# A change to a kernel

A Trainium2 kernel in raw Bass. Each change is traced through the code before it is run; then its result is given, and at the end why.

## The inputs

From the reference program:

~~~python
D_MODEL = 1024
BATCH = 1
SEQ = 512
DEPTH = 2
HEAD_DIM = 64
H_A = D_MODEL // HEAD_DIM
KV_A = 4
G_A = H_A // KV_A
WINDOW_A = 128
BLOCK_A = 128
H_B = D_MODEL // HEAD_DIM
DILATED_GROUPS = ((128, 1), (512, 4), (2048, 16))
N_GROUPS_B = len(DILATED_GROUPS)
BLOCK_B = 64
D_FF = -(-8 * D_MODEL // (3 * 256)) * 256
RMS_EPS = 1e-6
NEG = -1e30
DEPTH_2 = 1
CTX_LEN = 256
GRID_W = 64
H_M = 8
D_HM = 64
W_M = H_M * D_HM
H_R = 8
D_HR = 64
W_R = H_R * D_HR
MIX_W = W_M + W_R
W_LORA = 64
A_LORA = 64
G_LORA = 128
CONV_K = 3
CONV_CH = 2 * W_M + 3 * W_R
SECTION_WIDTHS = (W_M, W_M, W_R, W_R, W_R, W_M, W_M, 4 * H_M, W_LORA, W_LORA, A_LORA, G_LORA)
IN_COLS = sum(SECTION_WIDTHS)
SPLIT_POINTS = tuple(int(v) for v in np.cumsum(SECTION_WIDTHS)[:-1])
CHUNK = 64
N_GROUPS = 4
E_PER_GROUP = 8
N_EXPERTS = N_GROUPS * E_PER_GROUP
TOP_K_IN_GROUP = 2
D_EXPERT = 512
MOE_BLOCK = 256
ALPHA = (2.0 * DEPTH_2) ** 0.25
BETA = (8.0 * DEPTH_2) ** -0.25
DECAY_SCALE = math.exp(-0.5)
def setup_inputs(seed=0):
    out = dict(first_inputs(seed))
    for name, value in second_inputs(seed + 1).items():
        if name != "x":
            out[name + "_2"] = value
    return out
def setup_inputs(seed=0):
    import zlib
    import numpy as np
    out = dict(_drawn_inputs(seed))
    spreads = {}
    factors = {'norm_mix': 3.337,
     'sink_a': 21.344,
     'ctx_2': 3.955,
     'c_ctx_2': 3.542,
     'm_bias_i_2': 14.157,
     'm_bias_f_2': 2.698,
     'm_norm_w_2': 4.641,
     'r_kk_2': 138.409,
     'r_ka_2': 3.158,
     'r_norm_w_2': 4.119,
     'r_norm_b_2': 19.394,
     'ln2_b_2': 2.823,
     'rt_g_b_2': 19.681,
     'rt_e_b_2': 14.563}
    for name, (base, spread) in spreads.items():
        noise = np.random.default_rng([zlib.crc32(name.encode()), seed]).standard_normal(out[name].shape)
        drawn = base * np.exp(spread * noise) if base else spread * noise
        out[name] = jnp.asarray(drawn.astype(out[name].dtype))
    for name, factor in factors.items():
        out[name] = (out[name] * factor).astype(out[name].dtype)
    return out
~~~

## The kernel

This version passes the check below. Parts that the changes do not touch are left out, as marked.

~~~python
# ... lines 1 to 4 stand in the diff
F32 = mybir.dt.float32
F32R = mybir.dt.float32r
U32 = mybir.dt.uint32
FLAG = mybir.dt.bfloat16
ALU = mybir.AluOpType
ACT = mybir.ActivationFunctionType
AX = mybir.AxisListType
P = 128
D = 1024
DC = D // P
T = 512
TT = T // P
DH = 64
# ... lines 18 to 32 left out
class Weights:
# ... lines 34 to 71 left out
    def feed(self, sp, units, ahead=RING, first=0, rounds=0, between=None):
# ... lines 73 to 79 left out
        if between is not None:
# ... lines 81 to 89 left out
        for i in range(max(first, whole * RING), last):
            one(0, i)
def over(eng, count, step, body, least=2):
    whole = count // step if count // step >= least else 0
    if whole:
        with eng.Fori(0, whole) as j:
            for i in range(step):
                body(j, i)
    for i in range(whole * step, count):
        body(0, i)
def product(pe, dst, a, b, start, stop):
    pe.matmul(dst, a[0], b[0], start=start, stop=False)
    pe.matmul(dst, a[0], b[1], start=False, stop=False)
# ... lines 103 to 115 stand in the diff
        self.c, self.x, self.h, self.gain, self.columns, self.fresh = c, x, h, gain, columns, fresh
        self.squares = ctx.enter_context(nc.sbuf_tensor(f"{name}_squares", [P, 2, T], F32)) if fresh else None
    def names(self):
        return self.NAMES + (Squares.NAMES if self.fresh else ())
    def use(self, semaphores):
        n = len(self.NAMES)
        (self.h_hi_ready, self.h_lo_ready, self.summed, self.mean_ready, self.root_ready, self.rstd_ready, self.turned,
         self.columns_ready) = semaphores[:n]
        if self.fresh:
            self.sq = Squares(self.c, self.x, self.squares, semaphores[n:n + 2])
        return semaphores[len(self.names()):]
    def gain_of(self, k):
        return self.c.cols[:, self.gain + k:self.gain + k + 1]
    def scalar(self, act, k):
        if self.fresh:
# ... lines 131 to 135 left out
    def vector(self, dve, between=None):
        c = self.c
        for k in range(DC):
# ... lines 139 to 141 left out
            if k == 6 and not self.fresh:
                self.mean(dve)
        if self.fresh:
# ... lines 145 to 151 left out
        if self.columns and not self.fresh:
# ... lines 153 to 162 left out
    def tensor(self, pe):
        if self.fresh:
# ... lines 165 to 173 left out
class Squares:
    NAMES = ("squared", "added_up")
# ... lines 176 to 189 left out
            dve.tensor_tensor(total, total, self.tmp[:, k % 2, :], ALU.add).then_inc(self.added, 1)
def ffn_stage(nc, c, w, h, x, gain, name, next_gain=None, ahead=1, rows=()):
    with ExitStack() as ctx:
        def sb(n, shape, dt=F32):
            return ctx.enter_context(nc.sbuf_tensor(f"{name}_{n}", shape, dt))
        hidden = sb("hidden_hi", [P, FC, T], F32R), sb("hidden_lo", [P, FC, T], F32R)
        silu, whole = sb("silu", [P, 2, T]), sb("whole", [P, 2, T])
        normed, squares_of = Normed(ctx, nc, c, x, h, gain, name), sb("squares", [P, 2, T])
        zsum = sb("zsum", [P, T]) if next_gain is not None else None
        squares, added_up, gated, up_ready, z_added, sums_done, *rest = c.semaphores(
            name, ("squared", "added_up", "gated", "up_ready", "z_added", "sums_done") + normed.names() + ("gate_done", "silu_ready", "whole_ready", "hidden_hi_ready",
                   "hidden_ready", "down_done", "added"))
        sq = Squares(c, x, squares_of, (squares, added_up))
# ... lines 203 to 209 stand in the diff
                    rows_stored = nc.alloc_semaphore("rows_stored")
                    def store_rows():
                        for to, of in rows:
                            sp.dma_start(to, of, allow_slow_non_contiguous=True).then_inc(rows_stored, 16)
                    w.feed(sp, units, rounds=2, between=store_rows)
                    sp.wait_ge(rows_stored, 16 * len(rows))
                else:
                    w.feed(sp, units)
            @block.gpsimd
            def _(pool):
                over(pool, units - w.split + ahead, RING, lambda j, i: w.write_lo(pool, j, w.split + i))
            @block.tensor
            def _(pe):
# ... lines 223 to 255 left out
                if next_gain is not None:
# ... lines 257 to 282 left out
            def _(dve):
# ... lines 284 to 296 left out
                for m_ in range(DC):
# ... lines 298 to 302 left out
                    if next_gain is not None:
# ... lines 304 to 315 left out
class ContextNorm:
    NAMES = ("ctx_summed", "ctx_mean_ready", "ctx_centered", "ctx_squared", "ctx_square_summed", "ctx_var_ready", "ctx_root_ready",
             "ctx_rstd_ready", "ctx_scaled", "ctx_placed", "ctx_hi_ready", "ctx_lo_ready", "ctx_stored")
    def __init__(self, c, src, parts, rows, scale, shift, kept):
        self.c, self.src, self.parts, self.rows, self.scale, self.shift, self.kept = c, src, parts, rows, scale, shift, kept
# ... lines 321 to 367 left out
            act.activation(self.src[:, k, :], self.src[:, k, :], ACT.Identity, bias=self.shift(k), scale=self.scale(k)).then_inc(self.placed, 1)
            if k >= 1:
                self.high(act, k - 1)
        self.high(act, DC - 1)
    def high(self, act, k):
        act.wait_ge(self.placed, k + 1)
        act.copy(self.parts[0][:, k, :], self.src[:, k, :]).then_inc(self.hi_ready, 1)
def out_stage(nc, c, w, o, parts, x, name, kept=None, context=None):
    BANKS = 7 if context else 8
    with ExitStack() as ctx:
        chunk_done, added, o_hi_ready, o_ready, x_back, squared, added_up, *more = c.semaphores(
            name, ("chunk_done", "added", "o_hi_ready", "o_ready", "x_back", "squared", "added_up") + (ContextNorm.NAMES if context else ()))
        sq = Squares(c, x, ctx.enter_context(nc.sbuf_tensor(f"{name}_squares", [P, 2, T], F32)), (squared, added_up))
# ... lines 381 to 387 stand in the diff
                    sp.wait_ge(o_ready, DC)
                    sp.dma_start(x[:, :, :], kept).then_inc(x_back, 16)
                if context:
                    w.feed(sp, U_OUT - 1)
                    context.store(sp)
                    w.feed(sp, U_OUT, first=U_OUT - 1)
                    sp.wait_ge(context.stored, 32)
                else:
                    w.feed(sp, U_OUT)
            @block.gpsimd
            def _(pool):
                for n in range(w.split, U_OUT):
                    w.write_lo(pool, 0, n)
# ... lines 401 to 437 left out
            def _(dve):
# ... lines 439 to 443 left out
                if kept is not None:
# ... lines 445 to 454 left out
                        dve.wait_ge(w.lo_ready, w.split_at(w.at + U_OUT))
                        w.write_lo(dve, 0, U_OUT)
                    if context and m_ == 3:
                        context.scale_rows(dve)
                    if context and m_ == 4:
                        context.low(dve)
                sq.add(dve, DC - 1)
    w.end(U_OUT, 1)
def project_a_stage(nc, c, w, h, x, x_of, ident, gain, q, k_, v, scale, constants):
    KVC = 2
    bank = c.bank
    with ExitStack() as ctx:
        normed = Normed(ctx, nc, c, x, h, gain, "proj_a", columns=1, fresh=True)
# ... lines 468 to 474 stand in the diff
                    sp.dma_start(x[:, k, :], x_of[:, k, :]).then_inc(c.x_loaded[k], 16)
                w.load(sp, 1)
                sp.dma_start(c.ident[:, :], ident).then_inc(c.ident_loaded, 16)
                for n in range(2, RING):
                    w.load(sp, n)
                sp.dma_start(scale[0], scale[1]).then_inc(scale_loaded, 16)
                for to, of in constants:
                    sp.dma_start(to, of).then_inc(constants_loaded, 16)
                w.feed(sp, U_QKV_A)
                sp.wait_ge(constants_loaded, 16 * len(constants))
            @block.gpsimd
            def _(pool):
                for n in range(2, U_QKV_A):
# ... lines 488 to 554 left out
class Modulation:
    NAMES = ("cleared", "spread_ready", "pick_ready", "rows_turned", "strips_added", "mod_ready", "mod1_ready")
    def __init__(self, ctx, nc, c, w, cond, bias, mod, mod1):
        def sb(n, shape):
            return ctx.enter_context(nc.sbuf_tensor(f"ada_{n}", shape, F32))
# ... lines 560 to 562 left out
        self.spread, self.pick, self.rows = sb("spread", [P, DC, ADA_WIDE]), sb("pick", [P, ADA_WIDE]), sb("rows", [P, self.n_out * P])
    def use(self, semaphores):
        self.cleared, self.spread_ready, self.pick_ready, self.rows_turned, self.strips_added, self.mod_ready, self.mod1_ready = semaphores
# ... lines 566 to 583 left out
        rows = self.rows[:, :].rearrange("p (m q i) -> p q m i", q=ADA_TILES, i=ADA_WIDE)
# ... lines 585 to 603 left out
def attention_stage(nc, c, w, items, name, sink, project=None, modulation=None):
# ... lines 605 to 610 left out
    with ExitStack() as ctx:
        def sb(n, shape):
            return ctx.enter_context(nc.sbuf_tensor(f"{name}_{n}", shape, F32))
# ... lines 614 to 636 left out
        def PT_parts(i, half):
            at, parts = 0, []
            for place in PT(i, half):
                wide = min(place.shape[-1], items[i].keys - at)
                parts.append((place, at, wide))
                at += wide
            return parts
        def chunks_after(i):
            if not project or i >= N:
                return []
            pair, j = i // in_pair + 1, i % in_pair
            at = [n for n in range(per) if n * in_pair // per == j]
            return [(pair, n) for n in at] if pair < pairs else []
# ... lines 650 to 656 stand in the diff
                    w.feed(sp, project.units)
            if modulation:
                @block.sync
                def _(sp):
                    w.feed(sp, U_ADA)
            if project:
                @block.gpsimd
                def _(pool):
                    for n in range(w.split, project.units):
                        w.write_lo(pool, 0, n)
            @block.tensor
            def _(pe):
                def pair_chunk(pair, j, ks=range(DC)):
# ... lines 670 to 736 left out
            def _(dve):
                def scale_of(i):
                    dve.wait_ge(prob_ready, 2 * i + 2)
                    if sink is not None:
# ... lines 741 to 743 left out
                    src = den if sink is None else total
# ... lines 745 to 757 left out
                for i in range(N + LAG + 1):
                    if i < N:
# ... lines 760 to 768 left out
                        if sink is not None:
# ... lines 770 to 796 left out
            def _(act):
# ... lines 798 to 805 left out
                for i in range(N + LAG):
                    if i < N:
# ... lines 808 to 812 left out
                        if sink is not None:
# ... lines 814 to 836 left out
        rows = [slice(half * DH, (half + 1) * DH) for half in range(2)]
# ... lines 838 to 854 left out
        rows = [slice(half * DH, (half + 1) * DH) for half in range(2)]
# ... lines 856 to 881 left out
        src, dst, rstd = self.bank_of(pair, j), self.qk[pair % 2][:, j, :], self.c.rstd[:, :]
        if j != 1:
            src, rstd = (v.rearrange("p (i r) -> p r i", r=4) for v in (src, rstd))
            dst = dst.rearrange("p (r i) -> p r i", r=4)
        if j % 2 == 0:
            eng.scalar_tensor_tensor(out=dst, in0=src, scalar=self.scale[:, pair:pair + 1], in1=rstd, op0=ALU.mult, op1=ALU.mult).then_inc(copied, 1)
        else:
            eng.tensor_tensor(dst, src, rstd, ALU.mult).then_inc(copied, 1)
def values_b_stage(nc, c, w, h, x, gain, v, dist, constants):
    with ExitStack() as ctx:
        normed = Normed(ctx, nc, c, x, h, gain, "v_b", columns=2)
        whole_dist = ctx.enter_context(nc.sbuf_tensor("whole_dist", [P, TT, WIDE_B], F32))
        copied_act, copied_dve, dist_loaded, dist_ready, constants_loaded = normed.use(c.semaphores(
# ... lines 895 to 901 stand in the diff
                for to, of in constants:
                    sp.dma_start(to, of).then_inc(constants_loaded, 16)
                w.feed(sp, U_V_B)
                sp.wait_ge(constants_loaded, 16 * len(constants))
            @block.gpsimd
            def _(pool):
                for n in range(w.split, U_V_B + 1):
                    w.write_lo(pool, 0, n)
            @block.tensor
            def _(pe):
                normed.tensor(pe)
                for n in range(6):
                    g = n // 2
# ... lines 915 to 983 left out
class Entry:
    NAMES = ("zeroed", "mean_ready", "floor_ready", "power_ready", "power_root_ready", "x_scale_ready", "centered", "squared", "square_summed", "power_turned",
# ... lines 986 to 996 left out
        for to, of in self.loads:
# ... lines 998 to 1092 left out
        g.bm, g.rows = self.b, (self.low, self.reset, self.m)
    def use(self, semaphores):
        (self.dve_step, self.neg_ready, self.exp_ready, self.ln_ready, self.pre_ready, self.post_ready, self.turned, self.cleared) = semaphores
# ... lines 1096 to 1166 left out
def project_in_stage(nc, c, w, h, u, pads, entry, gates, constants):
# ... lines 1168 to 1173 left out
    gates.use(rest[len(Entry.NAMES):])
    ends = [n % 2 == 1 or n + 1 == len(items) for n in range(len(items))]
    def latent_only(m):
        return m // MC in (0, 2)
    taps = [8 if latent_only(m) else 10 for m in range(CONV_CHUNKS)]
    def convolved_by(m):
        return sum(taps[:m + 1])
    def complete(eng, n):
        if ends[n]:
            eng.wait_ge(w.used, w.at + n // 2 + 1)
        else:
            eng.wait_ge(chunk_done, sum(not e for e in ends[:n + 1]))
    def lat(n):
# ... lines 1187 to 1193 stand in the diff
            entry.store(sp)
            w.feed(sp, U_IN, 0)
            entry.finish(sp)
            sp.wait_ge(w.used, w.at + U_IN_COLUMNS)
            for to, of in constants:
                sp.dma_start(to, of).then_inc(constants_loaded, 16)
            sp.wait_ge(constants_loaded, 16 * len(constants))
        @block.gpsimd
        def _(pool):
            entry.gpsimd(pool)
            for part in (u.li, u.lf):
                pool.memset(part[:, :], 0.0).then_inc(blank, 1)
            pool.wait_ge(entry.stored, 16)
# ... lines 1207 to 1212 left out
            def block(n, unit, k, dst, toks):
                b = (n % 2 * DC + k) * P
                return product(pe, dst, [part[:, b:b + P] for part in unit], [part[k][:, toks] for part in h], k == 0, k == DC - 1)
# ... lines 1216 to 1253 left out
        def _(act):
# ... lines 1255 to 1262 left out
            for n, (kind, m) in enumerate(items):
# ... lines 1264 to 1266 left out
                if kind == "conv":
# ... lines 1268 to 1270 left out
                    middle = c.cols[:, COLS["conv"] + 4 * CONV_CHUNKS + m:COLS["conv"] + 4 * CONV_CHUNKS + m + 1]
# ... lines 1272 to 1304 left out
        def _(dve):
            entry.vector(dve, w)
            following = 2
            for n, (kind, m) in enumerate(items):
# ... lines 1309 to 1318 left out
                def weight(dy, dx):
                    col = COLS["conv"] + (3 * dy + dx) * CONV_CHUNKS + m
# ... lines 1321 to 1342 left out
                    gates.rates(dve)
                if m == GATES_AT + 5:
                    gates.scan_forward(dve)
                if m == GATES_AT + 6:
                    gates.scan_backward(dve)
                if m == GATES_AT + 7:
                    gates.edges(dve)
                if m == GATES_AT + 8:
                    gates.finish(dve)
            w.write_lo(dve, 0, U_IN - 1)
            dve.wait_ge(w.used, w.at + U_IN)
            for t in range(3, TAT):
                dve.tensor_copy(u.v1[:, t, :, 0:DH], VALUE_BANKS[t].rearrange("p (h e) -> p h e", e=DH)).then_inc(v_copied_dve, 1)
# ... lines 1356 to 1362 stand in the diff
                sp.dma_start(to, of).then_inc(constants_loaded, 16)
            sp.wait_ge(constants_loaded, 16 * len(constants))
        @block.tensor
        def _(pe):
            for d in range(2):
                for mm in range(MC):
                    n = d * MC + mm
                    if n >= 2:
                        pe.wait_ge(spread_copied, n - 1)
                    pe.matmul(c.wide[n % 2][:, 0:T], u.pair[:, n, :], g.inter[:, CTX:TA], start=True, stop=True)
                    end = 0 if d else P - 1
                    pe.matmul(c.wide[n % 2][:, T:T + TAT], u.pair[:, n, :], g.inter[:, end:TA:P],
                              start=True, stop=True).then_inc(spread, 1)
# ... lines 1376 to 1386 left out
def mlstm_stage(nc, c, u, g, hsum):
    with ExitStack() as ctx:
        def sb(n, shape):
            return ctx.enter_context(nc.sbuf_tensor(f"ml_{n}", shape, F32))
# ... lines 1391 to 1393 left out
        small = sb("small", [P, 3, 2, 4])
        SB = 3
        sq = nc.alloc_sbuf_tensor_at("ml_key_squares", [P, SB, TA], F32, offset=c.ring_at + 4 * 26 * P)
        key_norm = u.key_norm
        (k_turned, k_copied, kw_ready, gain_done, state_step, bm_spread, masked, exp_ready, qk_done, sc_ready, out_done,
         den_step, h_ready, h_added, sq_ready, square_summed, safe_ready) = c.semaphores("ml", (
             "k_turned", "k_copied", "kw_ready", "gain_done", "state_step", "bm_spread", "masked", "exp_ready", "qk_done",
             "sc_ready", "out_done", "den_step", "h_ready", "h_added", "sq_ready", "square_summed", "safe_ready"))
        steps = [(d, p, ORDER[d][p]) for p in range(TAT) for d in range(2)]
        groups = [(n, d, t, q) for n, (d, p, t) in enumerate(steps) if t >= 2 for q in range(2)]
        first_of = {}
        for i, (n, *_ ) in enumerate(groups):
            first_of.setdefault(n, i)
# ... lines 1407 to 1413 stand in the diff
                    if t >= 2:
                        pe.wait_ge(k_copied, t - 1)
                    for m in range(MC):
                        mm = pe.matmul(c.bank[t % 2][:, m * P:(m + 1) * P], u.conv[:, MC + m, t * P:(t + 1) * P], c.ident[:, :],
                                       start=True, stop=True)
                    mm.then_inc(k_turned, 1)
                def scores(n):
                    d, p, t = steps[n]
                    i = first_of[n]
                    if i >= 2:
                        pe.wait_ge(masked, 4 * i)
                        pe.wait_ge(sc_ready, i)
                    for q in range(2):
# ... lines 1427 to 1476 left out
            def _(act):
# ... lines 1478 to 1480 left out
                for m in range(MC):
                    if m >= SB:
                        act.wait_ge(square_summed, m - SB + 1)
                    act.activation(sq[:, m % SB, :], u.conv[:, 3 * MC + m, :], ACT.Square,
                                   scale=c.cols[:, COLS["r_kk"] + m:COLS["r_kk"] + m + 1]).then_inc(sq_ready, 1)
# ... lines 1486 to 1491 left out
            def _(dve):
# ... lines 1493 to 1518 left out
                for n, (d, p, t) in enumerate(steps):
# ... lines 1520 to 1534 left out
                    if following is not None:
# ... lines 1536 to 1566 left out
def rwkv_prepare_stage(nc, c, u, r, f, rates_of, mask_loads, ident, begun):
    N = 2 * MC
    RB = 2
    with ExitStack() as ctx:
        def sb(n, shape):
            return ctx.enter_context(nc.sbuf_tensor(f"rp_{n}", shape, F32))
# ... lines 1573 to 1588 left out
         edges_ready, exp_ready, m_done, masks_loaded, one_ka_ready, gain_step, edge_ready, gain_ready, lw_ready, blank_ready) = c.semaphores("rp", (
             "z_done", "sg_ready", "kap_ready", "a_done", "a_ready", "grown_ready",
             "rn_ready", "heads_ready", "spread", "kh_ready", "kmod_ready", "rk_ready", "minus_ready", "bonus_done", "bonus_ready", "g_done",
             "g_ready", "turned", "v_copied", "rates_loaded", "summed", "edges_ready", "exp_ready", "m_done",
             "masks_loaded", "one_ka_ready", "gain_step", "edge_ready", "gain_ready", "lw_ready", "blank_ready"))
        col = lambda name, m: c.cols[:, COLS[name] + m:COLS[name] + m + 1]
        rr, kk, rv = (u.conv[:, n * MC:(n + 1) * MC, :] for n in (2, 3, 4))
        order = [(m, d) for m in range(MC) for d in range(2)]
        weights1, since = rates[:, 0:DM], rates[:, DM:].rearrange("p (d t) -> p d t", d=2)
        own, other = (slice(1, P + 1), slice(0, P)), (slice(0, P), slice(1, P + 1))
        def tiles(x):
            return x.rearrange("p (j t) -> p j t", t=P)
        def halves(x):
# ... lines 1602 to 1608 stand in the diff
                for to, of in mask_loads:
                    sp.dma_start(to, of).then_inc(masks_loaded, 16)
                sp.wait_ge(blank_ready, RB)
                for i, (m, d) in enumerate(order):
                    sp.wait_ge(m_done, i + 1)
                    first = ORDER[d][0]
                    if i == 1:
                        sp.wait_ge(g_done, MC)
                    sp.dma_start(f.first[d][:, m, :, :], out[:, d, first, :, :]).then_inc(f.first_here[d], 16)
                    if first > 0:
                        sp.dma_start(f.scratch[d, 0:first, :, m].rearrange("t p a x -> p t a x"), out[:, d, 0:first, :, :]).then_inc(f.stored[d], 16)
                    sp.dma_start(f.scratch[d, first + 1:TAT, :, m].rearrange("t p a x -> p t a x"), out[:, d, first + 1:TAT, :, :]).then_inc(f.stored[d], 16)
                sp.wait_ge(masks_loaded, 16 * len(mask_loads))
# ... lines 1622 to 1792 left out
            def _(dve):
# ... lines 1794 to 1812 left out
                dve.tensor_scalar(one_ka[:, :], c.cols[:, COLS["r_ka"]:COLS["r_ka"] + MC], -1.0, 1.0, ALU.mult, ALU.add).then_inc(one_ka_ready, 1)
# ... lines 1814 to 1841 left out
def rwkv_stage(nc, c, r, f, masks, hsum, mixed, mo, room):
    with ExitStack() as ctx:
        def sb(n, shape, dt=F32):
            return ctx.enter_context(nc.sbuf_tensor(f"rw_{n}", shape, dt))
# ... lines 1846 to 1864 left out
        fresh = c.semaphores("rw", [f"{n}{d}" for n in names for d in both] + ["norm_step", "var_ready", "root_ready", "normed", "turned", "mixed",
                                                                               "x_taken", "root_inverted"])
        loaded = fresh[0:2], fresh[2:4]
        (au_done, filled, x_started, pair_done, pair_masked, xt_started, q_done, q_ready, xx_done, x_ready,
         tm_done, tm_copied, base_done, base_ready, u_first_done, u_first_moved, base_rest_done, base_rest_ready, u_done, u_ready, y_done, y_added, gain_done, s2_ready,
         s_ready, baseT_done, baseT_ready) = [fresh[n:n + 2] for n in range(4, 2 * len(names), 2)]
        norm_step, var_ready, root_ready, normed, turned, mixed_ready, x_taken, root_inverted = fresh[2 * len(names):]
# ... lines 1872 to 1874 left out
        half = [slice(0, DH), slice(DH, P)]
        LAST = LEVELS - 2
        def tile(p, d):
            return ORDER[d][p]
        def filled_by(p, d):
            return 2 * p + 2 * d
        def step_no(p, k, g):
            return 2 * (LAST * p + k - 1) + g
        def group(g):
            return slice(4 * g, 4 * g + 4)
        def earlier_x(p, k, d, g):
            return SLOTS * ((LAST - 1) * p + k - 1) + 2 * g + d
        def source(d):
# ... lines 1888 to 1894 stand in the diff
                    for d in (1, 0):
                        if p >= 3:
                            sp.wait_ge(gain_done[d], p - 1 - d)
                        if p == 1:
                            sp.wait_ge(f.stored[d], 16 * MC * (1 + (ORDER[d][0] > 0)))
                        sp.dma_start(F(p, d)[:, :, :, :], f.scratch[d, tile(p, d)]).then_inc(loaded[p % 2][d], 16)
            @block.gpsimd
            def _(pool):
                def fill(p, d):
                    if p >= 2:
                        pool.wait_ge(u_done[d], p - 1)
                    for y in (X, XT):
                        pool.tensor_copy(y[d][:, p % 2, :, :], masks.ident[:, :].unsqueeze(1).broadcast_to([P, NH, DH])).then_inc(filled[d], 1)
# ... lines 1908 to 2146 left out
            def _(dve):
# ... lines 2148 to 2227 left out
                def mix_hidden(m):
                    dve.wait_ge(turned, MC)
                    dve.scalar_tensor_tensor(out=mixed[:, m, :], in0=side[m // 2][m % 2], scalar=c.cols[:, COLS["m_norm_w"] + m:COLS["m_norm_w"] + m + 1],
# ... lines 2231 to 2335 left out
class HeadNorm:
    NAMES = ("hn_heads_ready", "hn_summed", "hn_centered", "hn_squared", "hn_square_summed", "hn_var_ready", "hn_root_ready", "hn_rstd_ready",
             "hn_gain_ready", "hn_spread", "hn_shift_ready", "hn_scaled", "hn_gained", "hn_mixed_ready", "x_back")
    def __init__(self, ctx, nc, c, mixed, g, bonus):
        self.c, self.g, self.bonus = c, g, bonus
        self.y = [mixed[:, MC + m, :] for m in range(MC)]
        self.sq, self.gain = (ctx.enter_context(nc.sbuf_tensor(f"hn_{n}", [P, MC, T], F32)) for n in ("sq", "gain"))
# ... lines 2343 to 2349 left out
    def col(self, name, m):
        return self.c.cols[:, COLS[name] + m:COLS[name] + m + 1]
# ... lines 2352 to 2402 left out
class RowNorm:
    NAMES = ("norm_step", "measured", "root_ready")
# ... lines 2405 to 2427 left out
def route_stage(nc, c, w, o, x, kept, g, bonus, rows, hT, consts, loads, route, tokens, tail_loads, tail_loaded, tail_rows, pair_rows, out, places):
    NR = E_GROUPS + EXPERTS
    rt, rt_bias, iota, earlier, pairs = consts
    with ExitStack() as ctx:
        def sb(n, shape, dt=F32):
            return ctx.enter_context(nc.sbuf_tensor(f"rt_{n}", shape, dt))
# ... lines 2434 to 2447 left out
        fresh = c.semaphores("route", list(RowNorm.NAMES) + list(HeadNorm.NAMES) + [
            "tile_done", "x_turned", "x_grown", "gated", "added", "normed_ready", "tokens_ready", "h_turned", "h_copied", "loaded", "logits_done",
            "dve_step", "shifted", "exp_ready", "gap_ready", "odds_ready", "members_ready", "ranks_done", "tokens_stored", "low_ready", "named_ready",
            "slots_done", "marked", "blank_ready"])
        (tile_done, x_turned, x_grown, gated, added, normed_ready, tokens_ready, h_turned, h_copied, loaded, logits_done,
         dve_step, shifted, exp_ready, gap_ready, odds_ready, members_ready, ranks_done, tokens_stored, low_ready, named_ready,
         slots_done, marked, blank_ready) = head.use(norm.use(fresh))
        later = [nc.alloc_semaphore(f"ex_{n}") for n in EXPERT_NAMES] + [nc.alloc_semaphore(f"tail_{n}") for n in TAIL_NAMES]
        spare_at = (nc.sbuf_base + 63) // 512 * 512 + 448
        places.update({"w_lo2": wide_at, "w_lo3": wide_at + 4 * UNIT, "squares": wide_at + 8 * UNIT, "w_hi1": spare_at})
        sb("spare", [P, (spare_at + 4 * UNIT - nc.sbuf_base) // 4])
        experts = experts_of(nc, c, w, route, tokens, pair_rows, tail_rows, tail_loaded, out, sb, places, tokens_stored, logits_done, blank_ready, later)
        counts = c.bank[0][:, 0:(TT + 1) * EXPERTS]
# ... lines 2461 to 2467 stand in the diff
                    w.load(sp, w.at + n)
                sp.dma_start(x[:, :, :], kept).then_inc(head.x_back, 16)
                for n in range(2, RING):
                    w.load(sp, w.at + n)
                for to, of in loads:
                    sp.dma_start(to, of).then_inc(loaded, 16)
                w.feed(sp, U_OUT2)
                sp.wait_ge(x_turned, 2 * TT)
                for to, of in tail_loads:
                    sp.dma_start(to, of).then_inc(tail_loaded, 16)
                for t in range(TT):
                    sp.wait_ge(tokens_ready, t + 1)
                    sp.dma_start(tokens[t * P:(t + 1) * P, :], h[:, t, :]).then_inc(tokens_stored, 16)
# ... lines 2481 to 2713 left out
        self.route, self.x, self.both, self.rows, self.rows_loaded, self.pair_rows, self.out = route, route.normed, both, rows, rows_loaded, pair_rows, out
# ... lines 2715 to 2787 left out
def experts_of(nc, c, w, route, tokens, pair_rows, tail_rows, rows_loaded, out, sb, places, tokens_stored, logits_done, blank_ready, semaphores):
# ... lines 2789 to 2794 left out
    rows, results = route.tokens, at("results", "results", [P, 2, D])
# ... lines 2796 to 2994 left out
                dve.wait_ge(h_hi_ready, e + (s + 1))
                dve.tensor_tensor(h_lo[:, :], HT[:, :], h_hi[:, :].bitcast(F32), ALU.subtract).then_inc(h_ready, 1)
        with dve.Fori(0, rounds_of(dve)) as r:
            x_part(EXPERTS * r, 0)
            for n in range(2, 4):
                lo(dve, EXPERTS * r, n)
            steps(dve, r, step)
            for n in range(2):
                lo(dve, EXPERTS * r + EXPERTS, n)
        tail.vector(dve)
    e = Bag()
    e.sync, e.gpsimd, e.tensor, e.scalar, e.vector = sync, gpsimd, tensor, scalar, vector
    e.hi, e.lo, e.rounds_ready, e.slots_ready = hi, lo, rounds_ready, slots_ready
    return e
def load_stage(nc, pairs, name):
    done = nc.alloc_semaphore(name)
    with nc.Block() as block:
        @block.sync
        def _(sp):
            for dst, src in pairs:
                sp.dma_start(dst, src).then_inc(done, 16)
            sp.wait_ge(done, 16 * len(pairs))
class Bag:
    pass
def second_block(nc, c, w, a, x, mod, mod1, mod_rows, ctx_parts, out, upto, dump):
    with ExitStack() as block_ctx:
        def sb(n, shape, dt=F32):
            return block_ctx.enter_context(nc.sbuf_tensor(n, shape, dt))
        c.same = sb("same", [P, P])
        route = Bag()
        route.share, route.rounds = sb("share", [P, TT, 2]), sb("rounds", [P, 1], U32)
        kept_at = (nc.sbuf_base + nc.sbuf_bytes_remaining - 4 * (DC * T + TT * D + 2 * P)) // 64 * 64
        route.normed = nc.alloc_sbuf_tensor_at("y2", [P, TT, D], F32, offset=kept_at)
# ... lines 3028 to 3030 left out
        def at(part, which=0, plus=False):
            return lambda k: (mod1 if plus else mod)[:, part * DC + k, which:which + 1]
        with ExitStack() as mixer_ctx:
            def sm(n, shape, dt=F32):
                return mixer_ctx.enter_context(nc.sbuf_tensor(n, shape, dt))
# ... lines 3036 to 3050 left out
            with ExitStack() as in_ctx:
                def si(n, shape, dt=F32):
                    return in_ctx.enter_context(nc.sbuf_tensor(n, shape, dt))
# ... lines 3054 to 3059 left out
                with ExitStack() as m_ctx:
                    def smm(n, shape, dt=F32):
                        return m_ctx.enter_context(nc.sbuf_tensor(n, shape, dt))
# ... lines 3063 to 3067 left out
                    with ExitStack() as p_ctx:
                        def sp_(n, shape, dt=F32):
                            return p_ctx.enter_context(nc.sbuf_tensor(n, shape, dt))
# ... lines 3071 to 3080 left out
                        entry = Entry(c, x, kept, h_parts, room[:, 5632:5632 + (DC + 6) * T].rearrange("p (k t) -> p k t", t=T),
                                      COLS["norm_final"], at(1, 0, True), at(0, 0), pads, loads)
# ... lines 3083 to 3088 left out
                    if upto == 6:
                        return dump(u.conv)
# ... lines 3091 to 3099 left out
                    if upto == 7:
                        return dump(hsum)
# ... lines 3102 to 3111 left out
            with ExitStack() as r_ctx:
                rwkv_stage(nc, c, r, f, masks, hsum, mixed, u.mo, c)
            if upto == 8:
                return dump(mixed)
# ... lines 3116 to 3134 left out
COLS = {}
def columns(names):
    at = 0
    for n, wide in names:
        COLS[n] = at
        at += wide
    return at
N_COLS = columns([("norm_mix0", DC), ("norm_mix1", DC), ("norm_ffn0", DC), ("norm_ffn1", DC), ("norm_final", DC),
# ... lines 3143 to 3145 left out
def first_block(nc, c, w, a, x, mod, mod1, mod_rows, ctx_parts, upto, dump):
    with ExitStack() as first:
# ... lines 3148 to 3151 left out
        with ExitStack() as layer:
            def sl(n, shape):
                return layer.enter_context(nc.sbuf_tensor(n, shape, F32))
            q, k_, v, o = sl("q_a", [P, DC, T]), sl("k_a", [P, 2, T]), sl("v_a", [P, TT, 2 * P]), sl("o_a", [P, DC, T])
            dist, sink, scale = sl("dist_a", [P, 3 * P]), sl("sink", [P, HEADS]), sl("q_scale_a", [P, 2 * DC])[:, 0:DC]
            cond, ada_b, ctx_in = sl("cond", [P, DC, 2]), sl("ada_b", [P, 6 * DC]), sl("ctx_in", [P, DC, CTX])
            project_a_stage(nc, c, w, h, x, a["x"], a["ident"], COLS["norm_mix0"], q, k_, v, (scale, a["q_scale_a"]),
                            [(dist[:, :], a["dist_a"]), (sink[:, :], a["sink"].partition_broadcast(P)), (cond[:, :, :], a["cond"]),
                             (ada_b[:, :], a["ada_b"]), (ctx_in[:, :, :], a["ctx"])])
            with ExitStack() as m_ctx:
                modulation = Modulation(m_ctx, nc, c, w, cond[:, :, :], ada_b[:, :], mod, mod1)
                attention_stage(nc, c, w, attention_a_items(q, k_, v, dist, o), "att_a", sink, modulation=modulation)
            parts = [layer.enter_context(nc.sbuf_tensor(f"ctx_{n}", [P, DC, CTX], F32R)) for n in ("hi", "lo")]
            context = ContextNorm(c, ctx_in, parts, layer.enter_context(nc.sbuf_tensor("ctx_rows", [P, 3, CTX], F32)),
                                  lambda k: mod1[:, DC + k, 1:2], lambda k: mod[:, k, 1:2], ctx_parts)
            out_stage(nc, c, w, o, h, x, "out_a", context=context)
        if upto == 1:
# ... lines 3169 to 3178 stand in the diff
            kept, o = nc.dram_tensor("x_kept", [P, DC, T], F32, kind="Internal").ap(), x
            qk = [sl(f"qk{i}", [P, 6, T]) for i in range(2)]
            dist, scale = sl("dist_b", [P, TT, WIDE_B], mybir.dt.bfloat16), sl("q_scale_b", [P, 2 * DC])[:, 0:DC]
            values_b_stage(nc, c, w, h, x, COLS["norm_mix1"], v,
                           (dist[:, :, :], a["dist_b"]), [(scale, a["q_scale_b"]), (kept, x[:, :, :])])
            attention_stage(nc, c, w, attention_b_items(qk, v, dist, o), "att_b", None, ProjectB(c, h, qk, scale))
            out_stage(nc, c, w, o, h, x, "out_b", kept=kept)
        if upto == 3:
            return dump(x)
        ffn_stage(nc, c, w, h, x, COLS["norm_ffn1"], "ffn1", COLS["norm_final"], ahead=0)
        if upto == 4:
            return dump(x)
        return True
def program(nc, a, out, upto=99, dump=None):
    with ExitStack() as ctx:
        def sb(n, shape, dt=F32):
            return ctx.enter_context(nc.sbuf_tensor(n, shape, dt))
# ... lines 3196 to 3200 left out
                c.ring_at = -(-nc.sbuf_base // 32) * 32
            ring.append(sb(f"ring{i}", [P, UNIT]))
        c.wide = [ctx.enter_context(nc.psum_tensor(f"wide{i}", [P, 1024], F32)) for i in range(4)]
        c.bank = [c.wide[i // 2][:, i % 2 * 512:(i % 2 + 1) * 512] for i in range(8)]
        c.ident = sb("ident", [P, P])
        c.ones = sb("ones", [P, P])
        c.cols = sb("cols", [P, N_COLS])
        c.x_cols = c.cols[:, COLS["norm_mix0"]:COLS["norm_mix0"] + TT]
        c.x_at = -(-nc.sbuf_base // 32) * 32
        x = sb("x", [P, DC, T])
        units = a["weights"].shape[0]
        w = Weights(ring, a["weights"], [nc.alloc_semaphore(f"loaded{i}") for i in range(RING)],
                    nc.alloc_semaphore("used"), nc.alloc_semaphore("unit_hi_ready"), nc.alloc_semaphore("unit_lo_ready"), units)
# ... lines 3214 to 3220 stand in the diff
                sp.dma_start(c.cols[:, :], a["cols"]).then_inc(c.cols_loaded, 16)
            @block.vector
            def _(dve):
                dve.memset(c.ones[:, :], 1.0)
        mod, mod1 = sb("mod", [P, 6 * DC, 2]), sb("mod1", [P, 6 * DC, 2])
        mod_rows = nc.dram_tensor("mod_rows", [4, D], F32, kind="Internal").ap()
        ctx_parts = [nc.dram_tensor(n, [P, DC, CTX], F32, kind="Internal").ap() for n in ("normed_ctx_hi", "normed_ctx_lo")]
        if not first_block(nc, c, w, a, x, mod, mod1, mod_rows, ctx_parts, upto, dump):
            return
        second_block(nc, c, w, a, x, mod, mod1, mod_rows, ctx_parts, out, upto, dump)
def blocks(wt):
    k, n = wt.shape
    return wt.reshape(k // P, P, n // P, P).transpose(2, 0, 1, 3)
# ... lines 3234 to 3243 left out
def first_block_units(i):
# ... lines 3245 to 3247 left out
    yield by_column_chunk(np.concatenate([qkv[:, :D][:, heads], qkv[:, D:D + 2 * P]], 1))
    yield by_row_chunk(qkv[:, D + 2 * P:])
    for g in range(6 * D // T):
        yield by_row_chunk(i["w_ada_2"][0][:, g * T:(g + 1) * T])
    yield by_column_chunk(out_a[heads, :])
    yield gate_and_up(i["w_gate"][0], i["w_up"][0])
    yield by_column_chunk(i["w_down"][0])
    b = i["w_qkv_b"][0].reshape(D, 3, 3, D)
    for g in range(3):
        for half in range(2):
            yield by_row_chunk(b[:, g, 2, half * T:(half + 1) * T])
    for m in range(DC):
        cols = slice(m * P, (m + 1) * P)
        yield by_column_chunk(np.concatenate([b[:, g, s, cols] for g in range(3) for s in range(2)], 1))
    yield by_column_chunk(i["w_out_b"][0])
    yield gate_and_up(i["w_gate"][1], i["w_up"][1])
    yield by_column_chunk(i["w_down"][1])
LA_ROWS = np.concatenate([np.arange(32 * q + NH, 32 * q + NH + 16) for q in range(4)])
def second_block_units(i):
# ... lines 3267 to 3275 left out
    yield by_column_chunk(np.concatenate(projected + [np.zeros((D, P), w_in.dtype)], 1))
    yield by_row_chunk(mv)
    yield by_row_chunk(i["w_out_2"][0])
    for s in range(EXPERTS + 1):
        if s < EXPERTS:
            yield by_row_chunk(i["ex_gate_2"][0, s])
            yield by_row_chunk(i["ex_up_2"][0, s])
        if s >= 1:
            yield by_row_chunk(i["ex_down_2"][0, s - 1])
# ... lines 3285 to 3301 left out
def mixer_constants():
# ... lines 3303 to 3308 left out
    before = [i[:, None] < i[None, :], i[:, None] > i[None, :]]
    upto = [b | np.eye(P, dtype=bool) for b in before]
    never = np.stack([np.where(u_, 0, -1e30) for u_ in upto], 1).astype(np.float32)
    pair_mask = np.stack([np.concatenate([np.roll(b, DH, 0), u_, b, u_], 1) for b, u_ in zip(before, upto)], 1).astype(np.float32)
# ... lines 3313 to 3315 left out
    since = [np.concatenate([u_.astype(np.float32) - u_[:, mid:mid + 1], u_[:, mid:mid + 1], whole], 1) for u_, mid in zip(upto, (DH - 1, DH))]
# ... lines 3317 to 3367 left out
def kernel(**inputs):
    import concourse.bacc as bacc
    from concourse.bass_utils import run_bass_kernel_spmd
# ... lines 3371 to 3377 left out
~~~

## The check

Each version is built for the chip and then run in the instruction-level simulator with its race detector on. The run must end, and the outputs must be finite and agree with the reference within bounds. A version can fail by a data race, a semaphore race, a deadlock, NaN or inf, wrong values, a read of memory that it has not written, or a refusal by the build. The simulator fills memory that was never written with NaN and refuses most reads of bytes that still belong to an earlier tile.

## Change 1, to the kernel above

~~~diff
--- before.py
+++ after.py
@@ -1,4 +1,4 @@
-from contextlib import ExitStack
+from contextlib import ExitStack, contextmanager, nullcontext
 import numpy as np
 import concourse.bass as bass
 from concourse import mybir
@@ -103,13 +103,27 @@
     return pe.matmul(dst, a[1], b[0], start=False, stop=stop)
 class Core:
     def __init__(self, nc):
-        self.nc, self.retired = nc, []
+        self.nc, self.retired, self.open = nc, [], None
     def semaphores(self, name, names):
         fresh = [self.nc.alloc_semaphore(f"{name}_{n}") for n in names]
+        if self.open is not None:
+            self.retired = self.retired + fresh
+            return fresh
         if self.retired:
             self.nc.clear_and_free_semaphores(self.retired)
         self.retired = fresh
         return fresh
+    @contextmanager
+    def joined(self):
+        if self.retired:
+            self.nc.clear_and_free_semaphores(self.retired)
+        self.retired = []
+        with self.nc.Block() as block:
+            self.open = block
+            yield
+            self.open = None
+    def block(self):
+        return self.nc.Block() if self.open is None else nullcontext(self.open)
 class Normed:
     NAMES = ("h_hi_ready", "h_lo_ready", "summed", "mean_ready", "root_ready", "rstd_ready", "turned", "columns_ready")
     def __init__(self, ctx, nc, c, x, h, gain, name, columns=0, fresh=False):
@@ -203,7 +217,7 @@
         gate_done, silu_ready, whole_ready, hidden_hi_ready, hidden_ready, down_done, added = normed.use(rest)
         bank = c.bank
         units = U_GATE_UP + U_DOWN
-        with nc.Block() as block:
+        with c.block() as block:
             @block.sync
             def _(sp):
                 if rows:
@@ -381,7 +395,7 @@
         bank = c.bank
         if context:
             context.use(more)
-        with nc.Block() as block:
+        with c.block() as block:
             @block.sync
             def _(sp):
                 if kept is not None:
@@ -468,7 +482,7 @@
         fresh = c.semaphores("proj_a", normed.names() + ("chunk_done", "copied", "v_done", "v_copied", "scale_loaded",
                                                         "constants_loaded"))
         chunk_done, copied, v_done, v_copied, scale_loaded, constants_loaded = normed.use(fresh)
-        with nc.Block() as block:
+        with c.block() as block:
             @block.sync
             def _(sp):
                 for k in range(DC):
@@ -650,7 +664,7 @@
         def unit_of(pair, j):
             n = (pair * per + j) // 2 + 1
             return n if j % 2 == 0 and n < project.units else None
-        with nc.Block() as block:
+        with c.block() as block:
             if project:
                 @block.sync
                 def _(sp):
@@ -895,7 +909,7 @@
             "v_b", normed.names() + ("copied_act", "copied_dve", "dist_loaded", "dist_ready", "constants_loaded")))
         def columns(n, t):
             return c.rstd_columns[:, min(n // 2, 1), t:t + 1]
-        with nc.Block() as block:
+        with c.block() as block:
             @block.sync
             def _(sp):
                 sp.dma_start(whole_dist[:, :, :], dist[1]).then_inc(dist_loaded, 16)
@@ -1187,7 +1201,7 @@
         return c.wide[n % 4][:, 0:T]
     def con(n):
         return c.wide[n % 4][:, T:TA]
-    with nc.Block() as block:
+    with c.block() as block:
         @block.sync
         def _(sp):
             entry.load(sp)
@@ -1356,7 +1370,7 @@
     w.end(U_IN)
 def gates_stage(nc, c, u, g, constants):
     cols_copied, spread, spread_copied, constants_loaded = c.semaphores("gates", ("cols_copied", "spread", "spread_copied", "constants_loaded"))
-    with nc.Block() as block:
+    with c.block() as block:
         @block.sync
         def _(sp):
             for to, of in constants:
@@ -1407,7 +1421,7 @@
         shown = list(first_of)
         assert shown[0] == MC
         BM, QK, OUT, GAIN = c.bank[0:2], c.bank[2:4], c.bank[4:6], c.bank[6:8]
-        with nc.Block() as block:
+        with c.block() as block:
             @block.tensor
             def _(pe):
                 for t in range(TAT):
@@ -1602,7 +1616,7 @@
             return x.rearrange("p (h j) t -> p h j t", h=2)
         def sums(i):
             return c.wide[i % 2][:, :].rearrange("p (h x) -> p h x", h=2)[:, :, 0:3 * (P + 2)].rearrange("p h (j t) -> p h j t", t=P + 2)
-        with nc.Block() as block:
+        with c.block() as block:
             @block.sync
             def _(sp):
                 sp.dma_start(rates[:, :], rates_of).then_inc(rates_loaded, 16)
@@ -1888,7 +1902,7 @@
             return d
         def by_four(bank, at):
             return bank[:, at:at + 4 * DH].rearrange("p (h t) -> p h t", h=4)
-        with nc.Block() as block:
+        with c.block() as block:
             @block.sync
             def _(sp):
                 for p in range(1, TAT):
@@ -2461,7 +2475,7 @@
         before, total = counts[:, 0:TT * EXPERTS], counts[:, TT * EXPERTS:]
         logits, SLOTS_AT = c.bank[2][:, 0:TT * NR], c.bank[1][:, 0:2 * P]
         TURN = c.wide[0], c.wide[2]
-        with nc.Block() as block:
+        with c.block() as block:
             @block.sync
             def _(sp):
                 for n in range(2):
@@ -3169,10 +3183,8 @@
             return dump(x)
         rows = [(mod_rows[n].rearrange("(k p) -> p k", p=P), source[:, part * DC:(part + 1) * DC, 0])
                 for n, source, part in ((GATE1, mod, 2), (SHIFT2, mod, 3), (SCALE2, mod1, 4), (GATE2, mod, 5))]
-        ffn_stage(nc, c, w, h, x, COLS["norm_ffn0"], "ffn0", rows=rows)
-        if upto == 2:
-            return dump(x)
-        with ExitStack() as layer:
+        with ExitStack() as layer, c.joined():
+            ffn_stage(nc, c, w, h, x, COLS["norm_ffn0"], "ffn0", rows=rows)
             def sl(n, shape, dt=F32):
                 return layer.enter_context(nc.sbuf_tensor(n, shape, dt))
             v = sl("v_b", [P, 3, TT, D])
@@ -3214,7 +3226,7 @@
         w.lo = lo
         c.x_loaded = [nc.alloc_semaphore(f"x_loaded{k}") for k in range(DC)]
         c.cols_loaded, c.ident_loaded = nc.alloc_semaphore("cols_loaded"), nc.alloc_semaphore("ident_loaded")
-        with nc.Block() as block:
+        with c.block() as block:
             @block.sync
             def _(sp):
                 w.load(sp, 0)
~~~

### Trace

1. Hunks in order.
 - Import: adds `contextmanager` and `nullcontext`.
 - `Core`: adds `open`. `semaphores` no longer clears while a block is open. `joined()` opens one `nc.Block()`, and `block()` hands back either a fresh Block or the open one.
 - `ffn_stage`, `out_stage`, `project_a_stage`, `attention_stage`, `values_b_stage`, `project_in_stage`, `gates_stage`, `mlstm_stage`, `rwkv_prepare_stage`, `rwkv_stage`, `route_stage`: `nc.Block()` becomes `c.block()`.
 - `first_block`: `ffn0`, `values_b_stage`, `attention_stage` "att_b" and `out_stage` "out_b" now run under one `c.joined()`. The `upto == 2` dump goes.
 - `program`: the opening block uses `c.block()`.

2. Stages outside the joined region. `self.open` is None there, so `c.block()` returns `self.nc.Block()` as before. That covers the opening block, `proj_a`, `att_a`, `out_a`, `ffn1` and the whole second block. `self.open = None` runs after the `yield`, so it is reset before `ffn1`. Nothing changes for these.

3. Semaphore names and clearing. `joined()` clears the retired list of `out_a` before opening its Block, the same point at which `ffn0` would have cleared it. Inside, each stage allocates a fresh set and `retired` grows. `ffn0` takes 2 + 4 + 8 + 7 = 21, `v_b` 8 + 5 = 13, `out_b` 7; the attention list is left out. The next `semaphores` call, for `ffn1`, clears them all after the joined Block has ended. No semaphore is cleared while a waiter lives, so no semaphore race shows here. The total cannot be formed, but the growth is a few dozen.

4. Several bodies per engine in one Block. Each stage decorates `@block.sync`, `@block.tensor` and so on, now more than once on the same Block. The printed lines show SP, Pool and PE each receiving `ffn0`'s program and then `v_b`'s. How the builder treats repeated decoration is not stated, and the verdict does not rest on it. What remains is that nothing printed separates the engines between stages: the Block end that stood between `ffn0` and `v_b` has been removed.

5. What SP does at that seam. In `ffn0`, with `rows` given, SP runs `w.feed(sp, units, rounds=2, between=store_rows)`, then `sp.wait_ge(rows_stored, 16 * len(rows))`, which is 64 for four rows. `store_rows` sends columns of `mod` and `mod1`, so that count says nothing about `x` or the down product. Then the `v_b` body begins: `sp.dma_start(whole_dist[:, :, :], dist[1]).then_inc(dist_loaded, 16)`, followed directly by
 `for to, of in constants: sp.dma_start(to, of).then_inc(constants_loaded, 16)`.
 No wait is printed between these, and there is no left-out gap between the diff's last line and the loop.

6. The constants by hand. The list is `[(scale, a["q_scale_b"]), (kept, x[:, :, :])]`. First trip: `q_scale_b` into `scale`. Second and last trip: DRAM `x_kept` from all of `x`, [128, 8, 512], 16 KiB per partition. Who writes `x` before that? The vector body of `ffn0`, in its loop `for m_ in range(DC)`, with the stage's semaphore named `added`. The add lines are left out, but the stage takes `x` as its residual and the next norm reads it. In the old version the Block's end stood between those adds and this DMA.

7. Could `w.feed` order it instead? The feed may load a unit once its ring slot is free, so it waits on `w.used`. The body is left out, but `feed` waits for the use of the stage's last unit before its last load. The last unit is used by the PE for the last down chunks, and their loads must precede that use. SP can therefore leave the feed only after the final down matmul, and the DVE add of chunk 7 also comes after that matmul. `w.used` also tells of units consumed, not of the DVE add of chunk 7 into `x`. Nothing printed orders the `x_kept` read after the write of `x[:, 7, :]`. On a typical schedule the DMA may read while the vector engine still has chunk 7 to add: a read against a write of the same SBUF bytes.

8. Does the end of `v_b` close it? `sp.wait_ge(constants_loaded, 16 * len(constants))` comes after the DMA and only orders what follows. The SP-side starting point is still free.

9. Second place: SBUF reuse. `ffn_stage` leaves its `ExitStack` before `v` is allocated, so the new tensors fall on its bytes. With FC = 2816/128 = 22, `hidden_hi` is 22·512·4 = 44 KiB, `hidden_lo` runs from 44 to 88 KiB, then `silu`, `whole` and `squares` of 4 KiB each end at 100 KiB, counted from a common base. The later stages place `v` at 0..48 KiB, the two `qk` at 48..72 KiB, then `dist` of 8·WIDE_B bytes, `scale`, and `whole_dist` of 16·WIDE_B bytes. WIDE_B is left out. For any value below about 3500, `whole_dist` starts below 100 KiB, and for a few hundred it lies inside `hidden_lo`. The down product reads both parts of `hidden` through `a[0]`/`a[1]` or `b[0]`/`b[1]` up to its last chunk. The `whole_dist` DMA of step 5 is ordered after those reads only by the feed's waits on `w.used`, so this is not a second race of the same kind.

10. Is `v` itself exposed? `v` is written by copies of PSUM after PE products of `v_b`. The Trainium skill's TensorE page says MATMULs start and complete in program order, so the `ffn0` reads of `hidden` precede the products whose results are copied. That half closes.

11. PSUM between stages. The PE starts `v_b`'s `normed.tensor(pe)` after `ffn0`'s last matmul, while the vector engine may still read the down banks. Which banks and waits apply is left out, so it is left undecided.

12. Deadlock and values. SP does not need anything from `v_b` to run ahead, and no circular wait appears. A stale chunk in `x_kept` would give wrong residuals in `out_b`, but the unordered access comes earlier and is what the race detector looks for. The new context managers are ordinary Python, and no operand shape changed.

13. Weighing. The surest fault is the SP DMA `x_kept` from `x` with no wait on `ffn0`'s adds. It comes from the removed Block end. The forecast is a data race at the `ffn0` to `v_b` seam.

Verdict before the run: it fails with a data race (chance of passing: 4 in 100).

### Result

The version failed with a semaphore race.

~~~text
SemaphoreRace: PE (I-2945) increments semaphore 125:ffn0_summed from 0 to 1 but is not ordered after Pool (I-2838), which cleared it: on hardware the increment may land before that and be discarded.
~~~

## Why change 1 failed

Another version passed the same check. Against the failing version (the hunks that bear on the fault; 13 others are left out):

~~~diff
--- before.py
+++ after.py
@@ -103,27 +103,13 @@
     return pe.matmul(dst, a[1], b[0], start=False, stop=stop)
 class Core:
     def __init__(self, nc):
-        self.nc, self.retired, self.open = nc, [], None
+        self.nc, self.retired = nc, []
     def semaphores(self, name, names):
         fresh = [self.nc.alloc_semaphore(f"{name}_{n}") for n in names]
-        if self.open is not None:
-            self.retired = self.retired + fresh
-            return fresh
         if self.retired:
             self.nc.clear_and_free_semaphores(self.retired)
         self.retired = fresh
         return fresh
-    @contextmanager
-    def joined(self):
-        if self.retired:
-            self.nc.clear_and_free_semaphores(self.retired)
-        self.retired = []
-        with self.nc.Block() as block:
-            self.open = block
-            yield
-            self.open = None
-    def block(self):
-        return self.nc.Block() if self.open is None else nullcontext(self.open)
 class Normed:
     NAMES = ("h_hi_ready", "h_lo_ready", "summed", "mean_ready", "root_ready", "rstd_ready", "turned", "columns_ready")
     def __init__(self, ctx, nc, c, x, h, gain, name, columns=0, fresh=False):
@@ -217,7 +203,7 @@
         gate_done, silu_ready, whole_ready, hidden_hi_ready, hidden_ready, down_done, added = normed.use(rest)
         bank = c.bank
         units = U_GATE_UP + U_DOWN
-        with c.block() as block:
+        with nc.Block(no_gpsimd_drain=True) as block:
             @block.sync
             def _(sp):
                 if rows:
@@ -3183,8 +3169,10 @@
             return dump(x)
         rows = [(mod_rows[n].rearrange("(k p) -> p k", p=P), source[:, part * DC:(part + 1) * DC, 0])
                 for n, source, part in ((GATE1, mod, 2), (SHIFT2, mod, 3), (SCALE2, mod1, 4), (GATE2, mod, 5))]
-        with ExitStack() as layer, c.joined():
-            ffn_stage(nc, c, w, h, x, COLS["norm_ffn0"], "ffn0", rows=rows)
+        ffn_stage(nc, c, w, h, x, COLS["norm_ffn0"], "ffn0", rows=rows)
+        if upto == 2:
+            return dump(x)
+        with ExitStack() as layer:
             def sl(n, shape, dt=F32):
                 return layer.enter_context(nc.sbuf_tensor(n, shape, dt))
             v = sl("v_b", [P, 3, TT, D])
~~~

The rule is in the message: an increment must be ordered after the clear of its semaphore, or it may be discarded.

The kernel's `semaphores` allocates first (`fresh = [self.nc.alloc_semaphore(...)...]`) and only then calls `clear_and_free_semaphores(self.retired)`. The numbers that `semaphores` returns are therefore never those cleared in that call. Through `semaphores`, a freed number returns at the next stage at the earliest, with a whole Block, and its end, between clear and use.

`joined()` reverses this: it clears and frees the retired `out_a` set, opens the Block, and only afterwards does `ffn_stage` allocate. Semaphore 125, now `ffn0_summed`, is likely one just freed by `out_a`; the message confirms that Pool (I-2838) cleared it. PE (I-2945) then raises it from 0 to 1 with no Block end between, and opening the Block evidently did not order the two.

The repair deletes `joined()` and the `open` branch and gives `ffn0` its own Block before the layer. That restores allocate-before-free, so it cures the cause. `no_gpsimd_drain=True` is a separate change.

A chip could be harmed: the Trainium skill's architecture page says engines run in parallel and synchronize only through semaphores. A discarded increment would leave a waiter short, likely a hang (not run).

The trace in hindsight. Step 3 went wrong. It called the clear in `joined()` "the same point at which `ffn0` would have cleared it" and concluded that "no semaphore is cleared while a waiter lives, so no semaphore race shows here". It tested waiters against the clear, never a later increment, and assumed the position of the allocation did not matter. The two methods stand side by side in the diff: one allocates before freeing, the other frees with no allocation yet made, so the next stage can receive the numbers just cleared. Its count of 21 names for `ffn0` is right.

The data race of steps 5 to 8 (`x_kept` from `x`) was not what the run reported. The `x_kept` read of `x` stays a likely further fault of the joined version (not run). The passing version restores the Block end after `ffn0`, which separates those accesses. Step 13 therefore ranked as "surest" a fault that comes after the seam into `ffn0`, where the clear already stood unordered.

To carry over. When a change moves a semaphore clear-and-free relative to the allocation of the next set, check whether a just-cleared number can be handed out again, and which Block end or wait orders the clear before another engine's first increment.
